# A change to a kernel

A Trainium2 kernel in Tile for eight cores. Each change is traced through the code before it is run; then its result is given, and at the end why.

## The inputs

From the reference program:

~~~python
D_MODEL = 1024
BATCH = 1
SEQ = 512
DEPTH = 2
CTX_LEN = 256
GRID_W = 64
DEEPNORM_ALPHA = (2.0 * DEPTH) ** 0.25
DEEPNORM_BETA = (8.0 * DEPTH) ** -0.25
LN_EPS = 1e-6
SSD_HEAD_DIM = 64
D_SSD = D_MODEL
SSD_HEADS = D_SSD // SSD_HEAD_DIM
SSD_GROUPS = 4
SSD_HPG = SSD_HEADS // SSD_GROUPS
SSD_STATE = 128
SSD_CHUNK = 128
CONV_W = 5
CONV_CH = D_SSD + 2 * SSD_GROUPS * SSD_STATE
POOL_GROUPS = 4
POOL_CH = D_MODEL // 8
POOL_WINDOWS = (2, 4, 8, 16)
POOL_OUT = D_MODEL // POOL_GROUPS
PEER_HEADS = 8
N_KEYS = 128
N_EXPERTS = N_KEYS * N_KEYS
PEER_TOPK = 16
PEER_QDIM = 256
D_HALF = PEER_QDIM // 2
PEER_BLOCK = 128
COL_B = D_SSD
COL_C = COL_B + SSD_GROUPS * SSD_STATE
COL_DTF = COL_C + SSD_GROUPS * SSD_STATE
COL_DTB = COL_DTF + SSD_HEADS
SCAN_COLS = COL_DTB + SSD_HEADS
COL_Z = SCAN_COLS
COL_POOL = COL_Z + D_SSD
COL_GP = COL_POOL + POOL_GROUPS * POOL_CH
COL_GS = COL_GP + D_MODEL
W_IN_COLS = COL_GS + D_MODEL
~~~

The reference program's inputs, by name, type and shape, before any split over the cores:

~~~text
x: bfloat16 [1, 512, 1024]
c: bfloat16 [1, 1024]
ctx: bfloat16 [1, 256, 1024]
c_ctx: bfloat16 [1024]
w_mod: bfloat16 [2, 1024, 6144]
b_mod: bfloat16 [2, 6144]
w_in: bfloat16 [2, 1024, 5664]
conv_w: bfloat16 [2, 5, 2048]
conv_b: bfloat16 [2, 2048]
a_log: bfloat16 [2, 2, 16]
dt_bias: bfloat16 [2, 2, 16]
d_skip: bfloat16 [2, 16]
ssd_norm_g: bfloat16 [2, 1024]
w_ssd_out: bfloat16 [2, 1024, 1024]
pool_w: bfloat16 [2, 4, 128, 256]
pool_scale: bfloat16 [2, 1024]
w_o: bfloat16 [2, 1024, 1024]
ln_g: bfloat16 [2, 2, 1024]
ln_b: bfloat16 [2, 2, 1024]
w_q: bfloat16 [2, 1024, 2048]
sub_keys: bfloat16 [2, 8, 2, 128, 128]
u_tab: bfloat16 [2, 16384, 1024]
v_tab: bfloat16 [2, 16384, 1024]
~~~

## The kernel

This version passes the check below. Parts that the changes do not touch are left out, as marked.

~~~python
import numpy as np
from contextlib import ExitStack, nullcontext
from concourse import mybir
import concourse.bass as bass
BF = mybir.dt.bfloat16
F16 = mybir.dt.float16
F32 = mybir.dt.float32
U16 = mybir.dt.uint16
A = mybir.AluOpType
AF = mybir.ActivationFunctionType
AX = mybir.AxisListType
GROUPS = [list(range(8))]
ALPHA = (2.0 * 2) ** 0.25
EPS = 1e-6
WINDOWS = (2, 4, 8, 16)
LN2 = 0.6931471805599453
def input_shard_spec():
    a = ("core_a", "core_b", "hbm")
    return {
        "x": (None, a, None),
        "ctx": (None, a, None),
        "w_mod": (None, None, a),
# ... lines 23 to 35 left out
def _box_counts(L, w):
    lo, hi = w // 2, w - 1 - w // 2
    t = np.arange(L)
    d = t[:, None] - t[None, :]
    m = ((d >= -lo) & (d <= hi)).astype(np.float64)
    return m, m.sum(0)
# ... lines 42 to 58 left out
    def __init__(self, name, T):
        self.hn = None
        self.name, self.T, self.NT, self.n = name, T, T // 128, T // 8
def kernel(tc, ins, outs):
    nc = tc.nc
    with ExitStack() as es:
        es.enter_context(nc.allow_non_contiguous_dma(reason="parameter loads"))
        es.enter_context(nc.allow_low_precision(reason="bf16 inputs"))
        es.enter_context(tc.block(name="body", schedule_with_timeline_sim=True))
        Kernel(tc, ins, outs, es).run()
class Kernel:
    def __init__(self, tc, ins, outs, es):
        self.tc, self.nc, self.ins, self.outs = tc, tc.nc, ins, outs
        self.sb = es.enter_context(tc.tile_pool(name="sb", bufs=1))
        self.psp = es.enter_context(tc.tile_pool(name="psp", bufs=4, space=bass.MemoryType.PSUM))
        self.uid = 0
        self.last = False
    def t(self, shape, dt, tag, bufs=1):
        self.uid += 1
        return self.sb.tile(shape, dt, name=f"{tag}_{self.uid}", tag=tag, bufs=bufs)
    def ps(self, shape, dt=F32, tag="sm"):
        self.uid += 1
        return self.psp.tile(shape, dt, name=f"ps{tag}_{self.uid}", tag=tag, bufs=2 if tag == "g" else 3)
    def xch(self, out, in_, pat, mode, stream=None):
        with self.tc.collective(replica_groups=GROUPS, shared_outs=[out], sems=1, stream=stream) as cc:
            inc = cc.remote_dma_broadcast_einops(out, in_, remote_sem=cc.sems[0], **{mode: pat})
            cc.wait_inc(cc.sems[0], inc, acquire=[out])
    def consts(self):
        nc, t = self.nc, self.t
        io = t([128, 128], F32, "io")
        nc.gpsimd.iota(io[:], pattern=[[1, 128]], base=0, channel_multiplier=0, allow_small_or_imprecise_dtypes=True)
        pi = t([128, 1], F32, "pi")
        nc.gpsimd.iota(pi[:], pattern=[[0, 1]], base=0, channel_multiplier=1, allow_small_or_imprecise_dtypes=True)
        self.ident = t([128, 128], BF, "ident")
        nc.vector.tensor_scalar(self.ident[:], io[:], pi[:, 0:1], None, A.is_equal)
# ... lines 94 to 98 left out
        for d, op in ((0, A.is_ge), (1, A.is_le)):
            tr = t([128, 128], F32, f"tri{d}")
            nc.vector.tensor_scalar(tr[:], io[:], pi[:, 0:1], None, op)
            self.tri.append(tr)
        self.neg2 = t([128, 2, 128], BF, "neg2")
        for j in range(2):
            nc.vector.tensor_scalar(self.neg2[:, j, :], io[:], pi[:, 0:1], -1e30, (A.is_lt, A.is_gt)[j], A.mult)
        self.identw = t([128, 128], F16, "identw")
        nc.vector.tensor_copy(self.identw[:], self.ident[:])
        self.ones = t([128, 128], F32, "ones")
# ... lines 109 to 123 left out
    def consts_late(self):
        self.iorep = self.t([128, 128, 16], BF, "iorep")
        self.nc.gpsimd.tensor_copy(self.iorep[:], self.iob[:].unsqueeze(2).to_broadcast([128, 128, 16]))
# ... lines 127 to 142 left out
    def load_cond(self, l):
        nc, ins, t = self.nc, self.ins, self.t
        W = t([128, 8, 768], BF, "ga")
        src = ins["w_mod"][l].rearrange("(k p) c -> p k c", p=128)
        for q in range(4):
            nc.sync.dma_start(out=W[:, 2 * q : 2 * q + 2, :], in_=src[:, 2 * q : 2 * q + 2, :])
        R = t([22, 128], BF, "rowc")
        eng = nc.scalar if l == 0 else nc.sync
        eng.dma_start(out=R[0:8, :], in_=ins["c"][0].rearrange("(k p) -> k p", p=128))
        eng.dma_start(out=R[8:16, :], in_=ins["c_ctx"].rearrange("(k p) -> k p", p=128))
        eng.dma_start(out=R[16:22, :], in_=ins["b_mod"][l].rearrange("(j p) -> j p", p=128))
        return dict(wmod=W, rowc=R)
    def load_small(self, l, P):
        nc, ins, t = self.nc, self.ins, self.t
        eng = nc.scalar if l == 0 else nc.sync
        R = t([52, 128], BF, "rows")
# ... lines 159 to 175 left out
        P.update(rows=R, dskb=dsk, cbr=cbr)
    def prep_small(self, l, P):
        nc, t = self.nc, self.t
        R = P["rows"]
        nc.vector.tensor_scalar(P["cbr"][:], P["cbr"][:], 0.5, None, A.mult)
        pt = self.ps([128, 49], BF)
# ... lines 182 to 200 left out
        P.update(par=par, hd=hdf, dsk=dskf, ps5=ps5, diag=dg)
    def mods(self, l, P):
        nc, t = self.nc, self.t
        W, R = P["wmod"], P["rowc"]
        pt = self.ps([128, 22], BF)
        nc.tensor.transpose(pt[:], R[:], self.ident[0:22, 0:22])
        pc = t([128, 22], F32, "parc")
        nc.vector.tensor_copy(pc[:], pt[:])
        sc = t([128, 8, 2], F16, f"silc{l}")
        cv = pc[:, 0:16].rearrange("p (s k) -> p k s", s=2)
        th = t([128, 8, 2], F32, "thc")
        nc.scalar.activation(th[:], cv, AF.Tanh, scale=0.5)
        nc.vector.tensor_scalar(th[:], th[:], 0.5, 0.5, A.mult, A.add)
        nc.vector.tensor_tensor(sc[:], th[:], cv, A.mult)
        pm = self.ps([128, 6, 2])
        for j in range(6):
            for k in range(8):
                nc.tensor.matmul(pm[:, j, :], lhsT=W[:, k, 128 * j : 128 * j + 128], rhs=sc[:, k, :], start=k == 0, stop=k == 7)
        mine = t([128, 6, 2], F32, f"modm{l}")
        nc.vector.tensor_tensor(mine[:], pm[:], pc[:, 16:22].unsqueeze(2).to_broadcast([128, 6, 2]), A.add)
        mod = t([128, 8, 6, 2], F32, f"mod{l}")
        self.xch(mod[:], mine[:], "R p j s -> S p R j s", "repeat")
        mv = mod[:].rearrange("p r j s -> p (r j) s")
        m = t([128, 2, 6, 8], F32, f"modv{l}")
        for s in range(2):
            nc.vector.tensor_copy(m[:, s], mv[:, :, s].rearrange("p (m k) -> p m k", k=8))
        for q in (1, 4):
            nc.vector.tensor_scalar(m[:, :, q, :], m[:, :, q, :], 1.0, None, A.add)
        P["mod"], P["mine"] = m, mine
    def fold(self, P, Pn, i, si, tag):
        nc = self.nc
        par, m = P["par"], Pn["mod"]
        s, h = (4, 3) if i == 0 else (1, 0)
        f = self.t([128, 2, 8], F32, tag)
        nc.vector.tensor_tensor(f[:, 0, :], par[:, 17 + 8 * i : 25 + 8 * i], m[:, si, s, :], A.mult)
        nc.vector.tensor_tensor(f[:, 1, :], par[:, 33 + 8 * i : 41 + 8 * i], m[:, si, s, :], A.mult)
        nc.vector.tensor_tensor(f[:, 1, :], f[:, 1, :], m[:, si, h, :], A.add)
        return f
    def load_layer(self, l, P, between=None):
        nc, ins, t = self.nc, self.ins, self.t
        W = ins["w_in"][l].rearrange("(k p) c -> p k c", p=128)
        wa = t([128, 8, 512], BF, "gac" if l == 0 else "sa_x")
        wb = t([128, 8, 256], BF, "wgt")
        pd = t([128, 8, 132], BF, "wpd")
        pid, g = self.pid, self.grp
        offs = [pid * 128, g * 128 + 1024, g * 128 + 1536, pid * 128 + 2080, pid * 128 + 3616, pid * 128 + 4640]
        def wa_(i):
            nc.sync.dma_start(out=wa[:, :, 128 * i : 128 * i + 128], in_=W[:, :, bass.ds(offs[i], 128)])
        nc.sync.dma_start(out=pd[:, :, 0:128], in_=W[:, :, bass.ds(g * 128 + 3104, 128)])
        nc.sync.dma_start(out=pd[:, :, 128:130], in_=W[:, :, bass.ds(pid * 2 + 2048, 2)])
        nc.sync.dma_start(out=pd[:, :, 130:132], in_=W[:, :, bass.ds(pid * 2 + 2064, 2)])
        wa_(0)
        if l == 0:
            between()
        with self.tc.issue_after(self.held.ins):
            wa_(1)
            wa_(2)
            wa_(3)
            for i in (4, 5):
                nc.sync.dma_start(out=wb[:, :, 128 * i - 512 : 128 * i - 384], in_=W[:, :, bass.ds(offs[i], 128)])
        P["win"], P["wgt"], P["wpd"] = wa, wb, pd
    def load_late(self, l, P):
        nc, ins, t = self.nc, self.ins, self.t
        ws = t([128, 8, 128], BF, "wssd")
        nc.sync.dma_start(out=ws[:], in_=ins["w_ssd_out"][l].rearrange("(k p) c -> p k c", p=128))
        pw = t([128, 128], BF, "poolw")
        nc.sync.dma_start(out=pw[:], in_=ins["pool_w"][l, 0])
        wo = []
        for q in range(4):
            wq_ = t([128, 8, 256], BF, "Gr%d" % q)
            nc.sync.dma_start(out=wq_[:], in_=ins["w_o"][l].rearrange("(k p) c -> p k c", p=128)[:, :, 256 * q : 256 * q + 256])
            wo.append(wq_)
        wq = t([128, 8, 256], BF, "wq")
        nc.sync.dma_start(out=wq[:], in_=ins["w_q"][l].rearrange("(k p) c -> p k c", p=128))
        sk = t([128, 2, 128], BF, "xb", bufs=2)
        nc.sync.dma_start(out=sk[:], in_=ins["sub_keys"][l, 0].rearrange("t k d -> k t d"))
        P.update(wssd=ws, poolw=pw, wo=wo, wq=wq)
        pt = self.ps([128, 2, 128], BF)
        for h in range(2):
            nc.tensor.transpose(pt[:, h, :], sk[:, h, :], self.ident[:])
        skT = t([128, 2, 128], BF, "skT")
        nc.vector.tensor_copy(skT[:], pt[:])
        P["skT"] = skT
    def load_u0(self, P, l=0):
        P["u0"] = self.t([128, 8, 1024], BF, "ga")
        src = self.ins["u_tab"][l].rearrange("(e p) d -> p e d", p=128)
        for q in range(4):
            self.nc.sync.dma_start(out=P["u0"][:, 2 * q : 2 * q + 2, :], in_=src[:, 2 * q : 2 * q + 2, :])
    def load_tabs(self, l, P, part=range(8), act=False):
        nc, ins, t = self.nc, self.ins, self.t
        uT = P["uT"] if "uT" in P else t([128, 8, 2048], BF, "uT")
        usrc = ins["u_tab"][l].rearrange("(e p) d -> p e d", p=128)
        for q in part:
            if "u0" in P and q < 4:
                ur = P["u0"][:, 2 * q : 2 * q + 2, :]
            else:
                ur = t([128, 2, 1024], BF, "gch", bufs=2)
                nc.sync.dma_start(out=ur[:], in_=usrc[:, 2 * q : 2 * q + 2, :])
            for e in range(2):
                pt = self.ps([128, 8, 128], BF, tag="g")
                for k in range(8):
                    nc.tensor.transpose(pt[:, k, :], ur[:, e, 128 * k : 128 * k + 128], self.ident[:])
                ee = 2 * q + e
                if ee % 2 or act:
                    nc.scalar.copy(uT[:, :, 128 * ee : 128 * ee + 128], pt[:])
                else:
                    nc.vector.tensor_copy(uT[:, :, 128 * ee : 128 * ee + 128], pt[:])
        P["uT"], P["l"] = uT, l
    def load_x(self, S):
        nc, t = self.nc, self.t
        src = self.ins["x" if S.name == "x" else "ctx"][0]
        xr = t([S.n, 1024], BF, "r" if S.name == "x" else "y2")
        nc.scalar.dma_start(out=xr[:], in_=src)
        pt = self.ps([128, 8, S.n], BF)
        for k in range(8):
            nc.tensor.transpose(pt[:, k, :], xr[:, 128 * k : 128 * k + 128], self.ident[0 : S.n, 0 : S.n])
        xs = t([128, 8, S.n], BF, "hs" if S.name == "x" else "mr")
        nc.vector.tensor_copy(xs[:], pt[:])
        S.res = t([128, 8, S.n], F32, "res_" + S.name)
        nc.vector.tensor_copy(S.res[:], pt[:])
        return xs
    def send_x(self, S, xs):
        S.xall = self.t([128, 8, 8, S.n], BF, "sa_" + S.name)
        self.xch(S.xall[:], xs[:], "R p k t -> S p k R t", "repeat", S.stream)
    def first_h(self, S, P):
        nc = self.nc
        m = P["mod"]
        si = 0 if S.name == "x" else 1
        S.h = self.t([128, 8, S.T], F16, "h_" + S.name)
        for k in range(8):
            src = S.xall[:, k].rearrange("p r t -> p (r t)")
            if k % 2:
                nc.scalar.activation(S.h[:, k, :], src, AF.Identity, scale=m[:, si, 1, k : k + 1], bias=m[:, si, 0, k : k + 1])
            else:
                nc.vector.tensor_scalar(S.h[:, k, :], src, m[:, si, 1, k : k + 1], m[:, si, 0, k : k + 1], A.mult, A.add)
    def gemm(self, S, W, c0):
        pt = self.ps([128, S.T], tag="mm")
        for k in range(8):
            self.nc.tensor.matmul(pt[:], lhsT=W[:, k, c0 : c0 + 128], rhs=S.h[:, k, :], start=k == 0, stop=k == 7)
        return pt
    def gemm2(self, S, W, c0, tag="mm"):
        pt = self.ps([128, S.T], tag=tag)
        pv = pt[:].rearrange("p (r t) -> p r t", r=8)
        hv = S.h[:].rearrange("p k (r t) -> p k r t", r=8)
        for off in range(0, S.n, 32):
            for k in range(8):
                self.nc.tensor.matmul(pv[:, :, off : off + 32], lhsT=W[:, k, c0 : c0 + 128], rhs=hv[:, k, :, off : off + 32], start=k == 0, stop=k == 7, skip_group_check=True)
        return pt
    def front(self, S, P, full):
        ni = 3 if full else 2
        S.cv = []
        split = S.h is S.hn and S.T == 512
        if not split:
            self.tok(S, P, full)
            with self.tc.issue_after(self.mark_dve.ins) if S.h is S.hn else nullcontext():
                self.dts(S, P)
        pt = [self.gemm2(S, P["win"], 0), self.gemm2(S, P["win"], 128)] if split else [self.gemm(S, P["win"], 0), self.gemm(S, P["win"], 128)]
        if split:
            pt.append(self.gemm2(S, P["win"], 256, "sm"))
            self.tok(S, P, full)
            self.dts(S, P)
        for i in range(ni):
            self.conv(S, P, i, pt[i])
            if i == 0 and full and not split:
                pt.append(self.gemm(S, P["win"], 256))
    def tok(self, S, P, full):
        nc, t = self.nc, self.t
        NT = S.NT
        S.u = t([128, NT, 128], BF, "u_" + S.name) if full else None
        S.dt = t([128, 4, NT], F32, "dt_" + S.name)
        c0 = 0 if full else 128
        for i in range(NT):
            pt = self.ps([128, 132 - c0])
            for k in range(8):
                nc.tensor.matmul(pt[:], lhsT=S.h[:, k, 128 * i : 128 * i + 128], rhs=P["wpd"][:, k, c0:132], start=k == 0, stop=k == 7)
            if full:
                nc.scalar.copy(S.u[:, i, :], pt[:, 0:128])
            nc.vector.tensor_tensor(S.dt[:, :, i], pt[:, 128 - c0 : 132 - c0], P["hd"][:, 0], A.add)
    def conv(self, S, P, i, pt):
        nc, t, T = self.nc, self.t, S.T
        pp = t([128, T + 4], BF, "pp")
        nc.gpsimd.memset(pp[:, 0:2], 0.0)
        nc.gpsimd.memset(pp[:, T + 2 : T + 4], 0.0)
        nc.vector.tensor_copy(pp[:, 2 : T + 2], pt[:])
        pc = self.ps([128, T], tag="mm")
        for tap in range(5):
            nc.tensor.matmul(pc[:], lhsT=P["diag"][:, 5 * i + tap, :], rhs=pp[:, tap : tap + T], start=tap == 0, stop=False)
        nc.tensor.matmul(pc[:], lhsT=P["cbr"][:, i, :], rhs=self.ones1[0:1, 0:1].to_broadcast([1, T]), start=False, stop=True)
        o = t([128, T], BF, f"cv{i}_" + S.name)
        th = t([128, T], F32, "th", bufs=2)
        nc.scalar.activation(th[:], pc[:], AF.Tanh)
        nc.vector.scalar_tensor_tensor(o[:], th[:], 1.0, pc[:], A.add, A.mult)
        S.cv.append(o)
    def gates(self, S, P):
        nc, t = self.nc, self.t
        T = S.T
        pt = self.gemm(S, P["win"], 384)
        S.sz = t([128, T], BF, "sz_" + S.name)
        th = t([128, T], F32, "th", bufs=2)
        nc.scalar.activation(th[:], pt[:], AF.Tanh, scale=0.5)
        nc.vector.scalar_tensor_tensor(S.sz[:], th[:], 1.0, pt[:], A.add, A.mult)
    def merge_gates(self, S, P):
        nc, t = self.nc, self.t
        T = S.T
        S.gates = []
        for i in range(2):
            with self.tc.issue_after(self.mark_pr.ins) if i and T == 512 else nullcontext():
                pt = self.gemm(S, P["wgt"], 128 * i)
            o = t([128, T], BF, f"sg{i}_" + S.name)
            nc.scalar.activation(o[:], pt[:], AF.Tanh, scale=0.5)
            S.gates.append(o)
    def dts(self, S, P):
        nc, t, NT = self.nc, self.t, S.NT
        na = t([128, 4, NT], F32, "na")
        nc.vector.scalar_tensor_tensor(na[:], S.dt[:], -1.0, S.dt[:], A.mult, A.min)
        nc.scalar.activation(na[:], na[:], AF.Exp)
        nc.scalar.activation(na[:], na[:], AF.Ln, bias=1.0)
        nc.vector.scalar_tensor_tensor(S.dt[:], S.dt[:], 0.0, na[:], A.max, A.add)
        S.dta = t([128, 4, NT], F32, "dta_" + S.name)
        nc.vector.tensor_tensor(S.dta[:], S.dt[:], P["hd"][:, 1].unsqueeze(2).to_broadcast([128, 4, NT]), A.mult)
    def ssd(self, S, P, full, init):
        self.ssd_pre(S)
        self.ssd_states(S, full)
        self.ssd_rec(S, full, init)
        if full:
            self.ssd_dec(S)
            self.gates(S, P)
    def ssd_pre(self, S):
        nc, t = self.nc, self.t
        T, NT, nm = S.T, S.NT, S.name
        pa = self.ps([128, 2, 4, NT])
        for d in range(2):
            nc.tensor.matmul(pa[:, 0, 2 * d : 2 * d + 2, :], lhsT=self.tri[d][:], rhs=S.dta[:, 2 * d : 2 * d + 2, :], start=True, stop=True)
        nc.tensor.matmul(pa[:, 1], lhsT=self.ones[:], rhs=S.dta[:], start=True, stop=True)
        nac = S.nac = t([128, 4, NT], F32, "nac_" + nm)
        nc.vector.tensor_scalar(nac[:], pa[:, 0], -1.0, None, A.mult)
        co = S.co = t([128, 4, NT], F32, "co_" + nm)
        nc.vector.tensor_tensor(co[:], pa[:, 1], nac[:], A.add)
        nc.scalar.activation(co[:], co[:], AF.Exp)
        nc.vector.tensor_tensor(co[:], co[:], S.dt[:], A.mult)
        cd = S.cd = t([128, 4, NT], F32, "cd_" + nm)
        nc.scalar.activation(cd[:], pa[:, 1], AF.Exp)
    def ssd_states(self, S, full):
        nc, t = self.nc, self.t
        T, NT, nm = S.T, S.NT, S.name
        xT, BT = S.cv[0], S.cv[1]
        co = S.co
        S.xdt, S.st = xdt, st = [None] * NT, [None] * NT
        S.order = order = range(NT) if NT == 2 else (0, 3, 1, 2)
        for c in order:
            sl = slice(128 * c, 128 * c + 128)
            pt = self.ps([128, 2, 128], BF)
            nc.tensor.transpose(pt[:, 0, :], xT[:, sl], self.ident[:])
            nc.tensor.transpose(pt[:, 1, :], BT[:, sl], self.ident[:])
            xb = t([128, 2, 128], BF, "xb", bufs=2)
            nc.vector.tensor_copy(xb[:], pt[:])
            xv = xb[:, 0, :].rearrange("s (h p) -> s h p", h=2).unsqueeze(1).to_broadcast([128, 2, 2, 64])
            sv = lambda z: z[:, :, c].rearrange("s (d h) -> s d h", d=2).unsqueeze(3).to_broadcast([128, 2, 2, 64])
            xs = t([128, 4, 64], BF, "xst")
            nc.vector.tensor_tensor(xs[:].rearrange("s (d h) p -> s d h p", d=2), xv, sv(co), A.mult)
            pst = self.ps([128, 4, 64])
            nc.tensor.matmul(pst[:], lhsT=xb[:, 1, :], rhs=xs[:], start=True, stop=True)
            stt = t([128, 4, 64], F32, "st", bufs=4)
            nc.vector.tensor_copy(stt[:], pst[:])
            st[c] = stt
            if full:
                xd = t([128, 4, 64], BF, "xdt", bufs=4)
                nc.gpsimd.tensor_tensor(xd[:].rearrange("s (d h) p -> s d h p", d=2), xv, sv(S.dt), A.mult)
                xdt[c] = xd
    def ssd_rec(self, S, full, init):
        nc, t = self.nc, self.t
        NT, nm, cd, st = S.NT, S.name, S.cd, S.st
        h = t([128, 4, 64], F32, "hst_" + nm)
        if init is None:
            nc.gpsimd.memset(h[:], 0.0)
        else:
            nc.gpsimd.tensor_copy(h[:], init[:])
        S.hin = hin = t([128, NT, 4, 64], BF, "hin") if full else None
        for i in range(NT):
            for d, eng in enumerate((nc.gpsimd, nc.gpsimd)):
                c = i if d == 0 else NT - 1 - i
                hs = h[:, 2 * d : 2 * d + 2, :]
                if full:
                    nc.scalar.copy(hin[:, c, 2 * d : 2 * d + 2, :], hs)
                    if i == NT - 1 and init is not None:
                        continue
                eng.tensor_tensor(hs, hs, cd[:, 2 * d : 2 * d + 2, c].unsqueeze(2).to_broadcast([128, 2, 64]), A.mult)
                eng.tensor_tensor(hs, hs, st[c][:, 2 * d : 2 * d + 2, :], A.add)
        S.hfin = h
    def ssd_states_all(self, S, full):
        nc, t = self.nc, self.t
        NT, co = S.NT, S.co
        S.order = range(NT)
        pt = self.ps([128, NT, 2, 128], BF)
        for c in range(NT):
            for i in range(2):
                nc.tensor.transpose(pt[:, c, i, :], S.cv[i][:, 128 * c : 128 * c + 128], self.ident[:])
        S.xdt, S.st = [], []
        for g in range(NT // 2):
            c2 = slice(2 * g, 2 * g + 2)
            xb = t([128, 2, 2, 128], BF, "st", bufs=4)
            nc.vector.tensor_copy(xb[:], pt[:, c2])
            xs = t([128, 2, 4, 64], BF, "st", bufs=4)
            pst = self.ps([128, 2, 4, 64], tag="mm" if full else "sm")
            for c in range(2):
                xv = xb[:, c, 0, :].rearrange("s (h p) -> s h p", h=2).unsqueeze(1).to_broadcast([128, 2, 2, 64])
                sv = lambda z: z[:, :, 2 * g + c].rearrange("s (d h) -> s d h", d=2).unsqueeze(3).to_broadcast([128, 2, 2, 64])
                nc.vector.tensor_tensor(xs[:, c].rearrange("s (d h) p -> s d h p", d=2), xv, sv(co), A.mult)
                nc.tensor.matmul(pst[:, c], lhsT=xb[:, c, 1, :], rhs=xs[:, c], start=True, stop=True)
                S.st.append(pst[:, c])
                if full:
                    xd = t([128, 4, 64], BF, "xdt", bufs=4)
                    nc.gpsimd.tensor_tensor(xd[:].rearrange("s (d h) p -> s d h p", d=2), xv, sv(S.dt), A.mult)
                    S.xdt.append(xd)
    def ssd_scan0(self, S):
        nc = self.nc
        h = S.hfin = self.t([128, 4, 64], F32, "hst_" + S.name)
        for d in range(2):
            hs, sl = h[:, 2 * d : 2 * d + 2, :], slice(2 * d, 2 * d + 2)
            nc.vector.tensor_tensor(hs, S.st[d][:, sl], S.cd[:, sl, 1 - d].unsqueeze(2).to_broadcast([128, 2, 64]), A.mult)
            nc.vector.tensor_tensor(hs, hs, S.st[1 - d][:, sl], A.add)
    def ssd_scan(self, S, init):
        nc, t, NT = self.nc, self.t, S.NT
        S.hin = hin = t([128, NT, 4, 64], BF, "hin")
# ... lines 525 to 534 left out
    def ssd_dec(self, S):
# ... lines 536 to 540 left out
        for c in S.order:
            sl = slice(128 * c, 128 * c + 128)
            pe = self.ps([128, 4, 128], tag="g")
            for j in range(4):
                nc.tensor.matmul(pe[:, j, :], lhsT=S.dta[:, j, c : c + 1].to_broadcast([128, 128]), rhs=self.tri[j // 2][:], start=j == 0, stop=False, skip_group_check=True)
            E = t([128, 4, 128], BF, "E", bufs=2)
            nc.scalar.activation(E[:], pe[:], AF.Exp)
            cs = Ct[:, c]
            nc.vector.tensor_tensor(cs, S.cv[2][:, sl].unsqueeze(1).to_broadcast([128, 4, 128]), E[:], A.mult)
            Cs[c] = cs
            nc.tensor.matmul(pe[:].rearrange("p (d h) l -> p d h l", d=2), lhsT=self.ident[:], rhs=self.neg2[:].unsqueeze(2).to_broadcast([128, 2, 2, 128]), start=False, stop=True, skip_group_check=True)
            dec = t([128, 4, 128], BF, "dec", bufs=2)
            for j in range(4):
                nc.scalar.activation(dec[:, j, :], pe[:, j, :], AF.Exp, bias=nac[:, j, c : c + 1])
            pcb = self.ps([128, 128])
            nc.tensor.matmul(pcb[:], lhsT=BT[:, sl], rhs=S.cv[2][:, sl], start=True, stop=True)
            cb = t([128, 128], BF, "cb", bufs=2)
            nc.vector.tensor_copy(cb[:], pcb[:])
# ... lines 559 to 561 left out
        S.W, S.Cs = W, Cs
    def ssd_out(self, S, P):
# ... lines 564 to 566 left out
        xdt, W, Cs, hin = S.xdt, S.W, S.Cs, S.hin
        py = self.ps([128, T], tag="mm")
        for c in range(NT):
            for hd in range(2):
# ... lines 571 to 575 left out
        S.yg = S.sz
# ... lines 577 to 580 left out
        for c in range(NT):
            self.mark_pr = nc.tensor.matmul(pr[:, c : c + 1], lhsT=sq[:, 128 * c : 128 * c + 128], rhs=self.ones1[:], start=True, stop=True)
        col = t([128, NT], F32, "col")
        nc.vector.tensor_copy(col[:], pr[:])
        cols = t([128, 8, NT], F32, "cols_" + nm)
        self.xch(cols[:], col[:], "R p c -> S p R c", "repeat", S.stream)
        S.cols = cols
    def ssd_norm(self, S, P):
        nc, t = self.nc, self.t
        T, NT, nm = S.T, S.NT, S.name
        cols = S.cols
        csel = t([128, NT, 8], F32, "csel")
        nc.vector.tensor_tensor(csel[:], cols[:].rearrange("p r c -> p c r"), self.sel[:].unsqueeze(1).to_broadcast([128, NT, 8]), A.mult)
        ss = t([128, NT], F32, "ss")
        nc.vector.tensor_reduce(ss[:], csel[:], AX.X, A.add)
        nc.vector.tensor_scalar(ss[:], ss[:], 1.0 / 256, EPS, A.mult, A.add)
        r = t([128, NT], F32, "rry")
        nc.gpsimd.tensor_tensor(r[:], ss[:], self.mhalf[:, 0:1].to_broadcast([128, NT]), A.pow)
        rs = t([128, 2, NT], BF, "rsp")
        nc.vector.tensor_copy(rs[:, 0, :], r[:])
        nc.vector.tensor_tensor(rs[:, 1, :], r[:], rs[:, 0, :], A.subtract)
        S.rs = rs
    def ssd_norm2(self, S, P):
        nc, t = self.nc, self.t
        T, NT, nm, rs = S.T, S.NT, S.name, S.rs
        pb = self.ps([128, T])
        for c in range(NT):
            for q in range(2):
                self.mark_pb = nc.tensor.matmul(pb[:, 128 * c : 128 * c + 128], lhsT=rs[:, q, c : c + 1].to_broadcast([128, 128]), rhs=self.ident[:], start=q == 0, stop=q == 1)
        yn = t([128, T], BF, "tb", bufs=2)
        self.mark_yn = nc.vector.scalar_tensor_tensor(yn[:], S.yg[:], P["par"][:, 15:16], pb[:], A.mult, A.mult)
        S.yall = t([128, 8, T], BF, "sa_" + nm)
        S.yn = yn
        self.xch(S.yall[:], yn[:], "R p t -> S p R t", "repeat", S.stream)
    def warm(self, src, n):
        pt = self.ps([128, 512], tag="mm")
        for _ in range(n):
            self.nc.tensor.matmul(pt[:, 0 : src.shape[-1]], lhsT=self.identw[:] if src.dtype == F16 else self.ident[:], rhs=src, start=True, stop=True)
    def pool(self, S, P):
        nc, t = self.nc, self.t
        T, NT, nm = S.T, S.NT, S.name
        self.merge_gates(S, P)
        mask = t([128, NT, T], BF, "vt", bufs=2)
        nc.sync.dma_start(out=mask[:], in_=S.dm[bass.ds(self.grp, 1)].rearrange("a (i p) t -> p (a i) t", p=128))
        icnt = t([128, T], F32, "r")
        nc.sync.dma_start(out=icnt[:], in_=S.di[bass.ds(self.grp, 1)].rearrange("a b t -> (a b) t").broadcast_to([128, T]))
        pm = self.ps([128, T], tag="mm")
        for i in range(NT):
            nc.tensor.matmul(pm[:], lhsT=S.u[:, i, :], rhs=mask[:, i, :], start=i == 0, stop=i == NT - 1)
        mx = t([128, T], BF, "tb", bufs=2)
        nc.vector.tensor_tensor(mx[:], pm[:], icnt[:], A.mult)
        pp = self.ps([128, T], tag="mm")
        nc.tensor.matmul(pp[:], lhsT=P["poolw"][:], rhs=mx[:], start=True, stop=True)
        S.gp = S.gates[0]
        nc.vector.tensor_scalar(S.gates[0][:], S.gates[0][:], 1.0, P["ps5"][:, 0:1], A.add, A.mult)
        nc.vector.tensor_tensor(S.gp[:], pp[:], S.gates[0][:], A.mult)
    def ln_in(self, S, v, part, ps, gate, res, nk):
        nc, n = self.nc, v.shape[-1]
        if part == 0:
            self.vq = self.t([128, 8, 2, n], BF, "y2")
        k = slice(part * nk, part * nk + nk)
        nc.vector.tensor_tensor(v[:, k], ps, gate[:, k].unsqueeze(2).to_broadcast([128, nk, n]), A.mult)
        nc.vector.scalar_tensor_tensor(v[:, k], res[:, k], ALPHA, v[:, k], A.mult, A.add)
        nc.vector.tensor_copy(self.vq[:, k, 0, :], v[:, k])
        self.mark_act = nc.scalar.activation(self.vq[:, k, 1, :], v[:, k], AF.Square)
    def layer_norm(self, S, v, i, P, f, off, n, out, send=None):
# ... lines 647 to 649 left out
        for k in range(8):
            nc.tensor.matmul(pst[:], lhsT=self.onesb[:], rhs=vq[:, k], start=k == 0, stop=k == 7)
        if self.last and out is not None:
            self.warm(vq[:, 0:4].rearrange("p k a t -> p (k a t)"), 29)
        mu = t([128, n], F32, "mu")
# ... lines 655 to 681 left out
    def tail(self, S, P):
        nc, t = self.nc, self.t
        T, n, nm = S.T, S.n, S.name
        si = S.si
        py = self.ps([128, T], tag="mm")
        for k in range(8):
            self.mark_wssd = nc.tensor.matmul(py[:], lhsT=P["wssd"][:, k, :], rhs=S.yall[:, k, :], start=k == 0, stop=k == 7)
# ... lines 689 to 696 left out
        S.mr = mr
    def tail2(self, S, P):
        nc, t = self.nc, self.t
        T, n, nm = S.T, S.n, S.name
        si, mr = S.si, S.mr
        m = P["mod"]
        v = t([128, 8, n], F32, "v")
        for q in range(2):
            pm = self.ps([128, 4, n], tag="mm")
            for i in range(4):
                o = 4 * q + i
                for k in range(8):
                    nc.tensor.matmul(pm[:, i, :], lhsT=P["wo"][o // 2][:, k, 128 * (o % 2) : 128 * (o % 2) + 128], rhs=mr[:, k, :], start=k == 0, stop=k == 7)
            self.ln_in(S, v, q, pm[:], m[:, si, 2, :], S.res, 4)
        if self.last:
            self.warm(mr[:].rearrange("p k t -> p (k t)"), 6)
        h2 = t([128, 8, n], F16, "hs")
        S.h = t([128, 8, T], F16, "h_" + nm)
        hv = S.h[:].rearrange("p k (r t) -> p k r t", r=8)
        self.layer_norm(S, v, 0, P, self.fold(P, P, 0, si, f"f0{nm}"), 0, n, h2, lambda: self.xch(hv, h2[:], "R p k t -> S p k R t", "repeat", S.stream))
    def peer_topk(self, S, off, P):
        nc, t = self.nc, self.t
        n, T, NT = 32, 256, 2
        hv = S.h[:].rearrange("p k (r t) -> p k r t", r=8)[:, :, :, off : off + n]
        qT = t([128, 2, T], F16, "pp")
        for h in range(2):
            pt = self.ps([128, T], tag="mm")
            for k in range(8):
                nc.tensor.matmul(pt[:].rearrange("p (r t) -> p r t", r=8), lhsT=P["wq"][:, k, 128 * h : 128 * h + 128], rhs=hv[:, k], start=k == 0, stop=k == 7)
            nc.scalar.copy(qT[:, h, :], pt[:])
        top = t([128, NT, 16], F32, "top", bufs=2)
        L = t([128, NT, 3, 16], BF, "L", bufs=2)
        for i in range(NT):
            pt = self.ps([128, 2, 128])
            for h in range(2):
                nc.tensor.matmul(pt[:, h, :], lhsT=qT[:, h, 128 * i : 128 * i + 128], rhs=P["skT"][:, h, :], start=True, stop=True)
            sc = t([128, 2, 128], F32, "st", bufs=4)
            nc.scalar.copy(sc[:], pt[:])
# ... lines 735 to 772 left out
        nc.vector.scalar_tensor_tensor(ex[:], ex[:], 1.0, ed[:], A.add, A.mult)
        sm = t([128, NT], F32, "smx")
        nc.vector.tensor_reduce(sm[:], ex[:], AX.X, A.add)
        nc.vector.reciprocal(sm[:], sm[:])
        nc.vector.tensor_tensor(L[:, :, 2, :], ex[:], sm[:].unsqueeze(2).to_broadcast([128, NT, 16]), A.mult)
        return L
    def peer_send(self, L, stream):
        nc, t = self.nc, self.t
        n, T, NT = 32, 256, 2
        LT = t([16, 3, T], BF, "hin")
        for i in range(NT):
            pt = self.ps([16, 3, 128], BF)
            for q in range(3):
                self.mark_send = nc.tensor.transpose(pt[:, q, :], L[:, i, q, :], self.ident[:])
            nc.scalar.copy(LT[:, :, 128 * i : 128 * i + 128], pt[:])
        Lk = t([128, 3, n], BF, "Lk", bufs=3)
        self.xch(Lk[:], LT[:], "R s c (S t) -> S (R s) c t", "rearrange", stream)
        return Lk
    def peer_build(self, Lk, stream):
        nc, t = self.nc, self.t
        Gs_, self.marks_g = [], []
        for b in range(2):
# ... lines 795 to 797 left out
            for q in range(2):
                o = t([128, 128, 16], BF, f"oh{q}")
                nc.vector.tensor_tensor(o[:], self.iorep[:], Lk[:, q, sl].unsqueeze(1).to_broadcast([128, 128, 16]), A.is_equal)
                oh.append(o)
            nc.vector.tensor_tensor(oh[0][:], oh[0][:], Lk[:, 2, sl].unsqueeze(1).to_broadcast([128, 128, 16]), A.mult)
            for q in range(4):
                pg = self.ps([128, 4, 128], tag="g")
                for z in range(4):
                    tt = 4 * q + z
                    self.mark_g = nc.tensor.matmul(pg[:, z, :], lhsT=oh[1][:, :, tt], rhs=oh[0][:, :, tt], start=True, stop=True)
                dst = Gs[:, :, 4 * q : 4 * q + 4]
                src = pg[:].rearrange("p t i -> p i t")
                nc.scalar.copy(dst, src)
            self.marks_g.append(self.mark_g)
            G = t([128, 8, 16, 16], BF, "Gr%d" % ((self.gi + b) % 4))
            Gs_.append(G)
            self.xch(G[:], Gs[:].rearrange("p (s i) t -> p s i t", s=8), "R p S i t -> S p R i t", "rearrange", stream)
        self.gi += 2
        return Gs_
    def peer_act(self, S, P, after={}, after_ex={}):
        nc, t = self.nc, self.t
        T, nm = S.T, S.name
        S.ga = t([128, 16, T], BF, "ga" if nm == "x" else "gac")
        ins = ex = None
        for e in range(16):
            ins = after.get(e, ins)
            ex = after_ex.get(e, ex)
            with self.tc.issue_after(ins.ins) if ins is not None else nullcontext():
                pt = self.gemm(S, P["uT"], 128 * e)
            with self.tc.issue_after(ex.ins) if ex is not None else nullcontext():
                nc.scalar.activation(S.ga[:, e, :], pt[:], AF.Gelu_apprx_tanh)
    def peer_mask(self, S, off, G):
        nc = self.nc
        gv = S.ga[:].rearrange("p e (r t) -> p e r t", r=8)
        for eh in range(4):
            es = slice(4 * eh, 4 * eh + 4)
            for b in range(2):
                w = gv[:, es, :, off + 16 * b : off + 16 * b + 16]
                nc.vector.tensor_tensor(w, w, G[b][:, :, es, :].rearrange("p r e t -> p e r t"), A.mult)
    def vload(self, l, q, vt=None):
        if vt is None:
            vt = self.t([128, 16, 256], BF, "vt", bufs=2)[:]
        ins = self.nc.sync.dma_start(out=vt, in_=self.ins["v_tab"][l].rearrange("(e p) d -> p e d", p=128)[:, :, 256 * q : 256 * q + 256])
        return vt, ins
    def hold(self, src, dt):
        return self.nc.sync.dma_start(out=self.t([128, 1], dt, "hold2")[:], in_=src)
    def vrest(self, l):
        w = self.t([128, 2, 16, 256], BF, "uT")
        return [self.vload(l, 2 + q, w[:, q])[0] for q in range(2)]
    def peer_out(self, S, off, n, P, nextP, v, pre=None):
        nc, t = self.nc, self.t
        nm, T = S.name, 8 * n
        si = S.si
        po = t([128, 8, T], BF, "h_c" if nm == "c" else "gac")
        gv = S.ga[:].rearrange("p e (r t) -> p e r t", r=8)[:, :, :, off : off + n]
        pov = po[:].rearrange("p d (s t) -> p d s t", s=8)
        pr = t([128, 2, 8, 4, n] if off else [128, 8, 8, n], BF, "sa_c")
        for d in range(8):
            if d == 2 and pre is not None:
                with self.tc.issue_after(mark.ins):
                    pre()
            vt = v[d // 2]
            pt = self.ps([128, T], tag="mm")
            for e in range(16):
                mark = nc.tensor.matmul(pt[:].rearrange("p (r t) -> p r t", r=8), lhsT=vt[:, e, 128 * (d % 2) : 128 * (d % 2) + 128], rhs=gv[:, e], start=e == 0, stop=e == 15)
            if d % 2:
                nc.vector.tensor_copy(po[:, d, :], pt[:])
            else:
                nc.scalar.copy(po[:, d, :], pt[:])
            if off and d % 4 == 3:
                dd = slice(d - 3, d + 1)
                self.xch(pr[:, d // 4], pov[:, dd], "R p d S t -> S p R d t", "rearrange", "a" if d == 3 else S.stream)
        if not off:
            self.xch(pr[:], pov, "R p d S t -> S p R d t", "rearrange", S.stream)
        return lambda: self.peer_fin(S, off, n, P, nextP, po, pr)
    def peer_fin(self, S, off, n, P, nextP, po, pr):
        nc, t = self.nc, self.t
        nm, si = S.name, S.si
        self.pr = pr
        m = P["mod"]
        v = t([128, 8, n], F32, "v")
        nq = 2 if off else 1
        for q in range(nq):
            if nextP is None and q:
                self.warm(po[:, 7, :], 8)
            ps = self.ps([128, 8 // nq, n], tag="mm")
            for r in range(8):
                nc.tensor.matmul(ps[:], lhsT=self.ident[:], rhs=pr[:, q, r] if off else pr[:, r], start=r == 0, stop=r == 7)
            self.ln_in(S, v, q, ps[:], m[:, si, 5, :], S.res[:, :, off : off + n], 8 // nq)
        if nextP is not None:
            hs = t([128, 8, n], F16, "hs")
            if off == 0:
                S.hn = t([128, 8, S.T], F16, "h_" + nm)
            hv = S.hn[:].rearrange("p k (r t) -> p k r t", r=8)[:, :, :, off : off + n]
            self.layer_norm(S, v, 1, P, self.fold(P, nextP, 1, si, f"f1{nm}"), off, n, hs, lambda: self.xch(hv, hs[:], "R p k t -> S p k R t", "repeat", S.stream))
            if off + n == S.n:
                S.h = S.hn
        else:
            self.layer_norm(S, v, 1, P, None, off, n, None)
    def finish(self, S, off, n):
        nc, t = self.nc, self.t
        xb = S.xb
        pt = self.ps([128, 2, 128], BF)
        for k in range(8):
            nc.tensor.transpose(pt[32 * (k // 2) : 32 * (k // 2) + 32, k % 2, :], xb[:, k, :], self.ident[:])
        xo = t([128, 256], BF, "r")
        nc.vector.tensor_copy(xo[:], pt[:].rearrange("p k c -> p (k c)"))
        xa = t([128, 8, 256], BF, "oh1" if off else "oh0")
        self.xch(xa[:], xo[:], "R p d -> S p R d", "repeat", None if off else "c")
        dst = self.outs[0][0].rearrange("(r p) d -> p r d", r=8)[off : off + n]
        for q in range(4):
            (nc.scalar if q % 2 else nc.sync).dma_start(out=dst[:, :, 256 * q : 256 * q + 256], in_=xa[32 * q : 32 * q + 32])
    def tables(self, X, C):
        import ml_dtypes
        nc, t = self.nc, self.t
        mx, ix, mc, ic = _pool_tables()
        selt = np.zeros((4, 8), np.float32)
        for g in range(4):
            selt[g, 2 * g : 2 * g + 2] = 1
        ds = nc.inline_tensor(selt)
        self.sel = t([128, 8], F32, "sel")
        nc.sync.dma_start(out=self.sel[:], in_=ds[bass.ds(self.grp, 1)].broadcast_to([128, 8]))
        pool_mask = nc.inline_tensor(mx.astype(ml_dtypes.bfloat16))
        pool_cnt = nc.inline_tensor(ix)
        X.dm, X.di = pool_mask, pool_cnt
        pool_mask_c = nc.inline_tensor(mc.astype(ml_dtypes.bfloat16))
        pool_cnt_c = nc.inline_tensor(ic)
        C.dm, C.di = pool_mask_c, pool_cnt_c
    def run(self):
        nc, t = self.nc, self.t
        self.pid = nc.sync.partition_id()
        self.grp = self.pid // 2
        X, C = Stream("x", 512), Stream("c", 256)
        X.si, C.si = 0, 1
        X.stream, C.stream = None, "c"
        self.gi = 0
        self.consts()
        P0 = self.load_cond(0)
        xs = [self.load_x(S) for S in (X, C)]
        self.send_x(X, xs[0])
        self.send_x(C, xs[1])
        self.mods(0, P0)
        self.warm(xs[0][:].rearrange("p k t -> p (k t)"), 16)
        def between():
            self.held = nc.sync.dma_start(out=t([128, 1], F32, "hold")[:], in_=P0["mine"][:, 0, 0:1])
        self.load_small(0, P0)
        self.load_layer(0, P0, between)
        with self.tc.issue_after(self.held.ins):
            self.tables(X, C)
        self.prep_small(0, P0)
        self.first_h(C, P0)
        self.front(C, P0, True)
        self.ssd(C, P0, True, None)
        self.first_h(X, P0)
        self.ssd_out(C, P0)
        self.front(X, P0, True)
        self.ssd_norm(C, P0)
        self.ssd_pre(X)
        self.ssd_states_all(X, True)
        self.ssd_scan(X, C.hfin)
        self.ssd_dec(X)
        self.gates(X, P0)
        with self.tc.issue_after(self.held.ins):
            self.load_late(0, P0)
        with self.tc.issue_after(self.held.ins):
            self.consts_late()
            self.load_u0(P0)
            self.ssd_norm2(C, P0)
            self.pool(C, P0)
            self.tail(C, P0)
            self.ssd_out(X, P0)
            self.ssd_norm(X, P0)
            self.ssd_norm2(X, P0)
            self.tail2(C, P0)
            self.load_tabs(0, P0, (4, 5, 6, 7, 0))
            self.pool(X, P0)
            self.tail(X, P0)
            with self.tc.issue_after(self.mark_wssd.ins), self.tc.issue_after(self.mark_mg.ins):
                self.load_tabs(0, P0, (1, 2, 3))
            self.tail2(X, P0)
            h1 = self.hold(X.h[:, 0, 0:1], F16)
            with self.tc.issue_after(h1.ins):
                P1 = self.load_cond(1)
            with self.tc.issue_after(self.mark_dve.ins):
                lc = self.peer_topk(C, 0, P0)
            lc = self.peer_send(lc, "c")
            h2 = self.hold(lc[:, 0, 0:1], BF)
            with self.tc.issue_after(h2.ins):
                vc, vi = zip(*[self.vload(0, q) for q in range(2)])
            self.peer_act(C, P0)
            self.mods(1, P1)
            with self.tc.issue_after(vi[1].ins):
                self.load_small(1, P1)
                self.load_layer(1, P1)
            gc = self.peer_build(lc, "c")
            la = self.peer_topk(X, 0, P0)
            ex_a = self.mark_ex
            lb = self.peer_topk(X, 32, P0)
            la = self.peer_send(la, "a")
            ga = self.peer_build(la, "a")
            lb = self.peer_send(lb, None)
            self.peer_mask(C, 0, gc)
            self.peer_act(X, P0, {}, {8: ex_a})
            self.peer_mask(X, 0, ga)
            self.prep_small(1, P1)
            gb = self.peer_build(lb, None)
            v = list(vc) + self.vrest(0)
            fin = self.peer_out(C, 0, 32, P0, P1, v)
            fin = self.peer_out(X, 0, 32, P0, P1, v, fin)
            self.peer_mask(X, 32, gb)
            self.peer_out(X, 32, 32, P0, P1, v, fin)()
            self.front(C, P1, False)
            h4 = self.hold(self.pr[:, 1, 7, 0, 0:1], BF)
            with self.tc.issue_after(h4.ins):
                self.load_u0(P1, 1)
            self.load_tabs(1, P1, (4, 5, 0, 1), True)
            self.front(X, P1, True)
            self.ssd_pre(C)
            self.ssd_pre(X)
            self.ssd_states_all(C, False)
            self.ssd_scan0(C)
            with self.tc.issue_after(vi[1].ins):
                self.load_late(1, P1)
            self.ssd_states_all(X, True)
            self.ssd_scan(X, C.hfin)
            self.ssd_dec(X)
            self.gates(X, P1)
            self.ssd_out(X, P1)
            self.ssd_norm(X, P1)
            self.ssd_norm2(X, P1)
            with self.tc.issue_after(self.mark_pb.ins), self.tc.issue_after(self.mark_yn.ins):
                self.load_tabs(1, P1, (2,))
            self.pool(X, P1)
            self.warm(X.yn[:], 5)
            self.last = True
            self.tail(X, P1)
            with self.tc.issue_after(self.mark_mg.ins):
                self.load_tabs(1, P1, (3,))
            self.tail2(X, P1)
            self.load_tabs(1, P1, (6, 7))
            h2 = self.hold(X.h[:, 0, 0:1], F16)
            with self.tc.issue_after(h2.ins):
                v = [self.vload(1, q)[0] for q in range(2)]
                v.append(self.vload(1, 2, self.t([128, 16, 256], BF, "sa_x")[:])[0])
            la = self.peer_topk(X, 0, P1)
            ex_a = self.mark_ex
            lb = self.peer_topk(X, 32, P1)
            ex_b = self.mark_ex
            la = self.peer_send(la, "a")
            after = {6: self.mark_send}
            ga = self.peer_build(la, "a")
            after[10], after[12] = self.marks_g
            lb = self.peer_send(lb, None)
            after[14] = self.mark_send
            gb = self.peer_build(lb, None)
            self.peer_act(X, P1, after, {5: ex_a, 11: ex_b})
            h3 = self.hold(gb[0][:, 0, 0, 0:1], BF)
            with self.tc.issue_after(h3.ins):
                v.append(self.vload(1, 3, self.t([128, 16, 256], BF, "uT")[:])[0])
            self.peer_mask(X, 0, ga)
            fin = self.peer_out(X, 0, 32, P1, None, v)
            self.peer_mask(X, 32, gb)
            def fin_a():
                fin()
                self.finish(X, 0, 32)
            self.peer_out(X, 32, 32, P1, None, v, fin_a)()
            self.finish(X, 32, 32)
~~~

## The check

Each version is built for the chip and then run in the instruction-level simulator with its race detector on. The run must end, and the outputs must be finite and agree with the reference within bounds. A version can fail by a data race, a semaphore race, a deadlock, NaN or inf, wrong values, a read of memory that it has not written, or a refusal by the build. The simulator fills memory that was never written with NaN and refuses most reads of bytes that still belong to an earlier tile. Tile gives a tile its slot at its first write; tiles of one tag take their slots in the order in which the code first writes them, while other ready work may be reordered; a deadlock over slots is found when the kernel is built.

## Change 1, to the kernel above

~~~diff
--- before.py
+++ after.py
@@ -346,6 +346,8 @@
             for k in range(8):
                 self.nc.tensor.matmul(pv[:, :, off : off + 32], lhsT=W[:, k, c0 : c0 + 128], rhs=hv[:, k, :, off : off + 32], start=k == 0, stop=k == 7, skip_group_check=True)
         return pt
+    def front_a(self, S, P):
+        S.pt = [self.gemm2(S, P["win"], 128 * i, "sm" if i == 2 else "mm") for i in range(3)]
     def front(self, S, P, full):
         ni = 3 if full else 2
         S.cv = []
@@ -354,15 +356,14 @@
             self.tok(S, P, full)
             with self.tc.issue_after(self.mark_dve.ins) if S.h is S.hn else nullcontext():
                 self.dts(S, P)
-        pt = [self.gemm2(S, P["win"], 0), self.gemm2(S, P["win"], 128)] if split else [self.gemm(S, P["win"], 0), self.gemm(S, P["win"], 128)]
+        pt = S.pt if split else [self.gemm(S, P["win"], 128 * i) for i in range(2 if full else 1)]
         if split:
-            pt.append(self.gemm2(S, P["win"], 256, "sm"))
             self.tok(S, P, full)
             self.dts(S, P)
         for i in range(ni):
             self.conv(S, P, i, pt[i])
-            if i == 0 and full and not split:
-                pt.append(self.gemm(S, P["win"], 256))
+            if i == 0 and not split:
+                pt.append(self.gemm(S, P["win"], 256 if full else 128))
     def tok(self, S, P, full):
         nc, t = self.nc, self.t
         NT = S.NT
@@ -1006,12 +1007,14 @@
             fin = self.peer_out(X, 0, 32, P0, P1, v, fin)
             self.peer_mask(X, 32, gb)
             self.peer_out(X, 32, 32, P0, P1, v, fin)()
+            self.front_a(X, P1)
             self.front(C, P1, False)
             h4 = self.hold(self.pr[:, 1, 7, 0, 0:1], BF)
             with self.tc.issue_after(h4.ins):
                 self.load_u0(P1, 1)
+            self.front(X, P1, True)
             self.load_tabs(1, P1, (4, 5, 0, 1), True)
-            self.front(X, P1, True)
+            h5 = self.hold(X.h[:, 0, 32:33], F16)
             self.ssd_pre(C)
             self.ssd_pre(X)
             self.ssd_states_all(C, False)
@@ -1026,7 +1029,7 @@
             self.ssd_norm(X, P1)
             self.ssd_norm2(X, P1)
             with self.tc.issue_after(self.mark_pb.ins), self.tc.issue_after(self.mark_yn.ins):
-                self.load_tabs(1, P1, (2,))
+                self.load_tabs(1, P1, (2,), True)
             self.pool(X, P1)
             self.warm(X.yn[:], 5)
             self.last = True
@@ -1034,7 +1037,8 @@
             with self.tc.issue_after(self.mark_mg.ins):
                 self.load_tabs(1, P1, (3,))
             self.tail2(X, P1)
-            self.load_tabs(1, P1, (6, 7))
+            with self.tc.issue_after(h5.ins):
+                self.load_tabs(1, P1, (6, 7))
             h2 = self.hold(X.h[:, 0, 0:1], F16)
             with self.tc.issue_after(h2.ins):
                 v = [self.vload(1, q)[0] for q in range(2)]
~~~

### Trace

1. Hunks in diff order.
- `front_a`: new method. Three `gemm2` calls fill `S.pt`: two PSUM tiles of tag "mm", one of tag "sm", each [128,512] fp32, one bank.
- `front`, list line: the split case takes `S.pt`; the other case makes two gemms if `full`, else one.
- `front`, split block: the third `gemm2` is gone. In the loop, the append at `i == 0` now serves every unsplit call, with column 256 or 128.
- `run`: `front_a(X, P1)` goes before `front(C, P1, False)`; `front(X, P1, True)` moves ahead of `load_tabs(1, P1, (4, 5, 0, 1), True)`; `h5` is a new one-column DMA into tag "hold2".
- `load_tabs(..., (2,), True)`: both copies go to the scalar engine.
- `load_tabs(..., (6, 7))` is traced under `issue_after(h5.ins)`.

2. Is `S.h` the layer-1 tile when `front_a` reads it? `peer_fin` sets `S.hn` at `off == 0` and `S.h = S.hn` at `off + n == S.n`. X has n = 64. Its first fin runs as `pre` inside `peer_out(X, 32, ...)`, at d = 2. Its second is called by the trailing `()`. So 32 + 32 = 64 has been met before `front_a`, and `X.h` is `X.hn`. C has n = 32, and its fin ran inside the earlier X call. `P1["win"]` comes from `load_layer(1, P1)`, traced well before. Every byte that `front_a` reads has a traced writer.

3. Which calls are split? In layer 0 `S.hn` is None, so both streams are unsplit. In layer 1 C has T = 256, unsplit, and X has T = 512, split. Only that X call reads `S.pt`, which `front_a` set. No name is missing.

4. List lengths. Unsplit and full: gemms at 0 and 128, then 256 appended at i = 0; `conv` takes pt[0], pt[1], pt[2], as before. C in layer 1: gemm at 0, then 128 appended after conv 0; `ni = 2`, so pt[1] exists when conv 1 asks. Split: `range(3)` gives columns 0, 128, 256. The indices hold.

5. PSUM slots: does holding two "mm" tiles across `front(C)` lock the tag? `ps` gives 3 to "mm", 3 to "sm", 2 to "g": 8 banks. The first-write order in "mm" becomes X0, X1, C0, C's `pc` 0, C1, C's `pc` 1, then X's `pc` 0 to 2.
X0 and X1 occupy two slots. C0 takes the third. `nc.vector.tensor_copy(pp[:, 2 : T + 2], pt[:])` is its only reader, so the slot is freed before `pc` 0 is first written. `pc` 0 is freed by the tanh and by `scalar_tensor_tensor`. C1 is written only after that, is copied and freed, and `pc` 1 follows.
The old line made both C gemms first. With X0 and X1 held, C0 and C1 would have wanted two slots where one remains: C1 before `pc` 0 in the code could still follow C0's copy, but `pc` 0 would then wait for C1's copy, whose `pp` waits for `pc` 0. The edited line removes that by making C1 after conv 0.

6. The same count in X: `pp` has one buffer, first written in the order C's two, then X's three. After C's second `pp` is read by `pc` 1, X's conv 0 copies X0 and frees its bank; `pc` 0 has a bank. Conv 1 copies X1, and conv 2 copies the "sm" tile. Slots come from the free ones at first write, not in rotation, so X0's bank is not demanded by C's `pc` 0. No cycle appears.

7. Tag "sm": X's third tile holds one of three. C's `tok` makes two tiles, X's `tok` four; each has its reader right behind it (the `S.dt` add, and for X also the `S.u` copy). Two slots turn over. `peer_fin` and `layer_norm` tiles precede X's tile in code order, so the second half of `X.hn` needs no bank that follows it. `layer_norm` is partly left out, but nothing of it is moved.

8. Accumulation in `gemm2` issued earlier: group off = 0 has `start` at k = 0 and `stop` at k = 7, then off = 32 starts. The Trainium skill's PSUM page says a `first_mm` clears the bits of the whole bank, not the data. Off = 0 is complete by then, since its eight matmuls precede in code and its half of `X.hn` is sent earlier. Columns of the two groups are disjoint: r*64 + 0..31 against r*64 + 32..63. C's matmuls between them lie in other banks. The function itself is untouched.

9. `front(X)` ahead of `load_tabs`. They share no tag. Neither reads what the other writes. The "uT" tile's previous holder is `vrest`, last read in `peer_out(X, 32)`, earlier still.

10. `h5`: `self.hold(X.h[:, 0, 32:33], F16)` reads column r = 0, t = 32, written by the off = 32 broadcast. The output tile is [128,1] F16, the same dtype. At that line `X.h` is still `X.hn`; `tail2` replaces it later, and the new "h_x" tile cannot be written until `h5` has read the old one. Tag "hold2" sees h1, h2, h4, h5, h2, h3 in turn, each tile touched by its own DMA alone, so its release needs nothing later. A DMA may read SBUF, so the operand is legal.

11. Could `issue_after(h5.ins)` close a cycle? It ties only instructions on `h5`'s engine, the two "gch" loads for q = 6 and 7, behind `h5`. `h5` depends on the broadcast and on `h4`'s slot, neither of which needs q = 6 or 7. For the "gch" slots, q = 4 and 5 are written first and freed by their transposes. Edges all run forward in trace order.

12. `load_tabs(1, P1, (2,), True)`: `q < 4`, so it reads `u0`. The two copies write uT columns 512 to 767 from "g" banks on the scalar engine, which may read PSUM and write SBUF. `mark_yn` is a vector instruction, and no vector copy remains to be tied to it; PE transposes still follow `mark_pb`. That order was for speed; the data dependences stay.

13. Removed waits: the third `gemm2` moved with its readers unchanged. `mark_dve`, used by C's `dts`, still holds the last value set before `front(C)`, since `front_a` sets no marks.

14. Weighing: the riskiest point is the pair of "mm" banks held across `front(C)`. It closes on `if i == 0 and not split: pt.append(self.gemm(S, P["win"], 256 if full else 128))`, which keeps C to one bank at a time. All other reads have a writer and no edge runs backwards. The forecast is a pass; the remaining doubt is a slot deadlock.

Verdict before the run: it passes the check (chance of passing: 88 in 100).

### Result

The version passed the check.

## Why change 1 passed

A near version deadlocked:

~~~text
concourse.bass_interp.DeadlockException: Deadlock detected!
Tile pp_573_3369 (needed by I-3370, InstMemset from kernel.py::383) is waiting for a slot of tag 'pp' of pool 'sb' (bufs=1); all of that tag's slots are held by pp_569_3354.
Tile psmm_570_3358 (needed by I-3359, InstMatmult from kernel.py::388) is waiting for a slot of tag 'mm' of pool 'psp' (bufs=3); all of that tag's slots are held by psmm_559_3257, psmm_560_3274, psmm_568_3345.
Tile E_661_3740 (needed by I-3741, InstActivation from kernel.py::548) is waiting for a slot of tag 'E' of pool 'sb' (bufs=2); all of that tag's slots are held by E_651_3702, E_656_3721.
[cut]
~~~

From that version to this one:

~~~diff
--- before.py
+++ after.py
@@ -357,5 +357,5 @@
             with self.tc.issue_after(self.mark_dve.ins) if S.h is S.hn else nullcontext():
                 self.dts(S, P)
-        pt = S.pt if split else [self.gemm(S, P["win"], 0), self.gemm(S, P["win"], 128)]
+        pt = S.pt if split else [self.gemm(S, P["win"], 128 * i) for i in range(2 if full else 1)]
         if split:
             self.tok(S, P, full)
@@ -363,6 +363,6 @@
         for i in range(ni):
             self.conv(S, P, i, pt[i])
-            if i == 0 and full and not split:
-                pt.append(self.gemm(S, P["win"], 256))
+            if i == 0 and not split:
+                pt.append(self.gemm(S, P["win"], 256 if full else 128))
     def tok(self, S, P, full):
         nc, t = self.nc, self.t
~~~

The risk is the three-slot "mm" tag. `front_a` writes two of X's "mm" tiles before `front(C, P1, False)`, and both stay held until X's convs copy them, which come later in `pp` order. One slot is left for C.

In the near version `[self.gemm(S, P["win"], 0), self.gemm(S, P["win"], 128)]` made both C gemms before any conv. C's column-0 tile could be copied to `pp_569_3354` and freed, and the column-128 tile took its slot. Counting the numbered names that `front_a`, `tok`, `dts`, `gemm` and `conv` make in code order, the held `psmm_559_3257` and `psmm_560_3274` are X's two and `psmm_568_3345` is C's second. `psmm_570_3358`, conv 0's `pc`, then had no slot. `psmm_568_3345` is freed only by its copy into `pp_573_3369`, which needs the one `pp` slot, held until `pc`'s matmuls read it: a cycle. The `E` line is likely a consequence.

This version makes one gemm for the non-full call, and `if i == 0 and not split:` appends the 128 gemm after conv 0. C's order is gemm, `pc`, gemm, `pc`, one slot at a time. The rule comes from the stated check: tiles of one tag are first written in code order, one slot each.

The trace in hindsight. The forecast was right. Step 5 decided it: two of three "mm" slots held by X, and C1's copy, `pp` and `pc` 0 waiting on each other under the old list. It described the near version's cycle before seeing the message. Step 6 carried the same count through X's convs. Step 13 rests partly on left-out lines, since no printed line sets `mark_dve`; step 7 also counts past `layer_norm`, which is partly left out. The pass settles the closing doubt about a slot deadlock, and the `h5` edge of step 11, for the build and simulator; no run on a chip is shown.

To carry over. When a change writes PSUM tiles early and holds them across another stage, count the slots left in that tag and walk that stage's first writes in code order, including any single-buffer tile whose release depends on a later tile of the same tag.
